# A change to a kernel

A Trainium2 kernel in raw Bass. Each change is traced through the code before it is run; then its result is given, and at the end why.

## The inputs

From the reference program:

~~~python
D_MODEL = 1024
BATCH = 1
SEQ = 512
DEPTH = 1
N_MIXERS = 2
POOL_EXPAND = 2
D_POOL = POOL_EXPAND * D_MODEL
POOL_WINDOWS = (2, 4, 8, 16)
N_POOL_GROUPS = len(POOL_WINDOWS)
POOL_GROUP = D_POOL // N_POOL_GROUPS
HEAD_DIM = 64
N_HEADS = D_MODEL // HEAD_DIM
N_KV = 4
HPG = N_HEADS // N_KV
D_ATT = N_HEADS * HEAD_DIM
D_KV = N_KV * HEAD_DIM
N_BRANCH = 3
CMP_BLOCK = 32
CMP_STRIDE = 16
CMP_HIDDEN = 4 * HEAD_DIM
SEL_BLOCK = 64
SEL_TOPN = 8
WINDOW = 256
Q_BLOCK = 64
NSA_SPLITS = (D_ATT, D_KV, D_KV, D_KV, D_KV, D_KV, D_KV, D_ATT, N_BRANCH * N_HEADS)
NSA_VALUE_SLOTS = (2, 4, 6)
D_NSA_IN = sum(NSA_SPLITS)
N_POOL_LAYERS = (DEPTH + N_MIXERS - 1) // N_MIXERS
N_NSA_LAYERS = DEPTH // N_MIXERS
DN_ALPHA = (2.0 * DEPTH) ** 0.25
DN_BETA = (8.0 * DEPTH) ** -0.25
LN_EPS = 1e-5
NEG_INF = -1e30
FORCE_SCORE = 1e9
CHUNK = 64
MIX_WIDTH = D_MODEL
CONV_W = MIX_WIDTH // 2
LRU_W = MIX_WIDTH - CONV_W
N_CONV_HEADS = 8
N_LRU_HEADS = 8
CONV_HD = CONV_W // N_CONV_HEADS
def setup_inputs(seed=0):
    out = dict(first_inputs(seed))
    for name, value in second_inputs(seed + 1).items():
        if name != "x":
            out[name + "_2"] = value
    return out
def setup_inputs(seed=0):
    import zlib
    import numpy as np
    out = dict(_drawn_inputs(seed))
    spreads = {}
    factors = {'pool_scale': 8.0,
     'norm1_g_2': 5.534,
     'conv_b_b_2': 3.409,
     'b_r_2': 21.672,
     'b_i_2': 8.0,
     'gn_a_2': 52.439,
     'gn_b_2': 59.463,
     'norm2_g_2': 25.721,
     'final_g_2': 25.55}
    for name, (base, spread) in spreads.items():
        noise = np.random.default_rng([zlib.crc32(name.encode()), seed]).standard_normal(out[name].shape)
        drawn = base * np.exp(spread * noise) if base else spread * noise
        out[name] = __import__('jax').numpy.asarray(drawn.astype(out[name].dtype))
    for name, factor in factors.items():
        out[name] = (out[name] * factor).astype(out[name].dtype)
    return out
~~~

## The kernel

This version passes the check below. Parts that the changes do not touch are left out, as marked.

~~~python
import concourse.bass as bass
from concourse import mybir
from contextlib import ExitStack
P = 128
T = 512
NT = T // P
DM = 1024
KD = DM // P
WINDOWS = (2, 4, 8, 16)
NG = len(WINDOWS)
GC = 4
PAD = 16
# ... lines 13 to 18 left out
ADA_RING = 2
GAP_BANKS = (0, 1, 4, 5, 0, 1, 4, 5)
# ... lines 21 to 28 stand in the diff
DVE_SLOT, ACT_SLOT = 88, 105
WSLOTS = 4
NIN = NG * 8
NWO = 16
NRES = 6
# ... lines 34 to 39 stand in the diff
EIGHT = 8
# ... lines 41 to 49 stand in the diff
ALPHA = 2.0 ** 0.25
LOWEST = -3.0e38
C_C, C_SCALE = 0, 8
C_CONVA, C_CONVB = 24, 36
C_CBB, C_BR, C_BI, C_LAM, C_GNA, C_GNB, NPAR = 52, 56, 60, 64, 68, 72, 76
def mixers_and_peer(nc, x, xT, par, ln_g, ln_b, w_in, w_grp, w_out, w_ada, b_ada, norm1, w_in2,
# ... lines 56 to 58 left out
    with ExitStack() as ctx:
        def sb(name, shape, dt=f32):
            return ctx.enter_context(nc.sbuf_tensor(name, shape, dt))
        def sem(name):
            return ctx.enter_context(nc.semaphore(name))
        XRES = (nc.sbuf_base + 31) // 32 * 32
        xres = sb("xres", [P, NT, DM])
        ada = sb("ada", [P, 6, DM])
        LNW = (nc.sbuf_base + 31) // 32 * 32
        lnw = sb("lnw", [P, 2, DM])
        ident = sb("ident", [P, P])
        ones = sb("ones", [P, P])
        headmean = sb("headmean", [P, P])
        pars = sb("pars", [P, NPAR])
        cact = sb("cact", [P, KD])
        invcnt = sb("invcnt", [P, PAD])
        stats = sb("stats", [P, 17])
# ... lines 76 to 78 left out
        KB = 256
        ARENA = (nc.sbuf_base + 31) // 32 * 32
        arena = sb("arena", [P, 156 * KB])
        def view(kb, n):
            at = int(kb * KB)
            return arena[:, at:at + n]
# ... lines 85 to 111 left out
        h1T_hl = parts("h1T_hl", 0, KD, T)
        wout2 = view(60, KD * DM).rearrange("p (k f) -> p k f", k=KD)
        yT = view(92, 2 * NJ * T).rearrange("p (t k f) -> p t k f", t=NT, k=2 * NJ)
        tmp = [view(108 + 2.015625 * i, T + 4) for i in range(15)]
        xrp, cx, rt, iu, den, aa, om, hh, gg, gcs, vp, ya, sqa, sqb, rn = tmp
# ... lines 117 to 122 stand in the diff
        diag = view(56, RING * P).rearrange("p (r f) -> p r f", r=RING)
        h2 = view(92, NT * DM).rearrange("p (t f) -> p t f", t=NT)
        cur = lnw[:, 1, 0:2 * NKEYS].rearrange("p (c n) -> p c n", c=2)
        cand = lnw[:, 1, 256:512].rearrange("p (a b) -> p a b", a=TOPK)
        gate, dots, acts = (lnw[:, 1, 512 + 32 * i:544 + 32 * i].rearrange("p (e n) -> p e n", e=2) for i in range(3))
        idxf = lnw[:, 1, 608:624]
        keys = view(144, HEADS * NKEYS).rearrange("p (h n) -> p h n", h=HEADS)
        h2T = lnw[:, 0, :].rearrange("p (k f) -> p k f", k=KD)
# ... lines 131 to 134 left out
        h2next = junk2 = ada[:, 1, :]
# ... lines 136 to 162 left out
        def mm_count(n):
            return n + 1 if n < NSEQ else n + 1 - NRES
# ... lines 165 to 181 left out
        ps = [ctx.enter_context(nc.psum_tensor(f"ps{i}", [P, T], f32)) for i in range(8)]
# ... lines 183 to 185 left out
        raw_arr = [sem(f"raw_arr{r}") for r in range(WSLOTS)]
        raw2_arr = [sem(f"raw2_arr{r}") for r in range(WSLOTS)]
        res_arr = [sem(f"res_arr{r}") for r in range(NRES)]
        hi_ready, lo_ready = sem("hi_ready"), sem("lo_ready")
        w_mm = sem("w_mm")
        x_hi, x_lo = sem("x_hi"), sem("x_lo")
        yin_hi_ready, yin_lo_ready = sem("yin_hi_ready"), sem("yin_lo_ready")
        h1_hi, h1_lo = sem("h1_hi"), sem("h1_lo")
        grp_arr, ntmp_in = sem("grp_arr"), sem("ntmp_in")
        ada_arr = [sem(f"ada_arr{r}") for r in range(ADA_RING)]
        bd_in, keys_in, wout2_in, wq_in, fing_in = map(sem, ("bd_in", "keys_in", "wout2_in", "wq_in", "fing_in"))
        consts = sem("consts")
        vconsts = sem("vconsts")
        cact_ready = sem("cact_ready")
        u_ready = sem("u_ready")
        z_ready = sem("z_ready")
# ... lines 202 to 208 left out
        ada_copied, ada_scaled = sem("ada_copied"), sem("ada_scaled")
        yout_mm = sem("yout_mm")
# ... lines 211 to 216 stand in the diff
        xr_copied, gg_ready, gc_copied, sig_ready, sq_ready = map(
            sem, ("xr_copied", "gg_ready", "gc_copied", "sig_ready", "sq_ready"))
        cx_ready, yb_ready, ya_ready, yT_ready = map(sem, ("cx_ready", "yb_ready", "ya_ready", "yT_ready"))
        v_ready = sem("v_ready")
        tanh_ready = sem("tanh_ready")
        om_ready, om_root = sem("om_ready"), sem("om_root")
        var_ready, row_ready, root_ready = sem("var_ready"), sem("row_ready"), sem("root_ready")
        rn_ready = sem("rn_ready")
        h2n_ready = sem("h2n_ready")
        y2_mm, y2_read, h2_ready, h2_tr, h2T_ready = map(
# ... lines 227 to 229 left out
        slot_free = sem("slot_free")
# ... lines 231 to 250 left out
        def _(sp):
# ... lines 252 to 300 left out
            sp.wait_ge(yout_mm, NT)
            load_chunk(FIRST2 + WSLOTS - 1)
            sp.dma_start(norm2g, row_on_all(norm2)).then_inc(norm2_in, 16)
            sp.wait_ge(bd_zero, 2)
            for e in range(2):
                r = slice(64 * e, 64 * e + 64)
# ... lines 307 to 318 stand in the diff
            with sp.Fori(0, NT - 1, 1) as t:
                for half in range(2):
                    sp.wait_ge(out_ready, 2 * t + half + 1)
                    c = slice(half * T, (half + 1) * T)
                    sp.dma_start(out[bass.ds(t * P, P), c], outb[:, c]).then_inc(out_stored, 16)
                sp.wait_ge(out_stored, 32 * t + 32)
                sp.sem_inc(outb_free, 1)
            sp.wait_ge(low_half, 1)
# ... lines 327 to 329 left out
        def _(pool):
# ... lines 331 to 360 left out
                    if b == 2 * PAIR0[g] + 1:
                        load_grp(g)
# ... lines 363 to 369 stand in the diff
                        pool.wait_ge(slot_free, 2 * TOPK * i + TOPK * e + n + 1)
                        pool.sem_inc(pool_go, 1)
                        if n % EIGHT == 0:
                            pool.wait_ge(idx_ready, 4 * i + 2 * e + n // EIGHT + 1)
                            pool.sem_inc(pool_go, 1)
# ... lines 375 to 378 left out
        def _(pe):
            mm = nc.tensor.matmul
# ... lines 381 to 452 left out
            for t in range(NT):
                for c in range(NWO - NRES, NWO):
                    if t == 0:
                        pe.wait_ge(lo_ready, NIN + c + 1)
                    last = wout_mm(c, t, False, c == NWO - 1)
# ... lines 458 to 468 left out
            def head_means(n):
                pe.wait_ge(vconsts, 1)
                pe.wait_ge(sq_ready, n + 1)
                if n >= 2:
# ... lines 473 to 484 stand in the diff
                    if j == 0 and s < 2:
                        pe.wait_ge(ada_copied, 2 + 4 + s + 1)
                    if j == 0 and s == GB:
                        pe.wait_ge(ada_scaled, 3)
                    chunk_mm(ps[s], hl_of(n), h1T_hl, halves=h1_lo if n == FIRST2 else None)
# ... lines 490 to 492 left out
                    if s == GR:
# ... lines 494 to 499 left out
                        mm(ps[5][:, :], lhsT=bdr[:, j, :], rhs=cx[:, 0:T], start=True, stop=True).then_inc(gates_mm, 1)
                        mm(ps[6][:, :], lhsT=bdi[:, j, :], rhs=cx[:, 0:T], start=True, stop=True).then_inc(gates_mm, 1)
            def wout2_mm(t, half, n):
                bank = ps[Y2_BANK[t] + half]
                k = W_OUT2_ORDER[n]
                last = mm(bank[:, :], lhsT=yT[:, t, k, :], rhs=wout2[:, k, half * T:(half + 1) * T],
# ... lines 506 to 512 stand in the diff
            for n in range(2):
                wout2_mm(0, 0, n)
            head_means(2 * NJ - 2)
            head_means(2 * NJ - 1)
            for n in range(2, 6):
                wout2_mm(0, 0, n)
            pe.wait_ge(gg_ready, NJ)
            for n in range(6):
                wout2_mm(0, 1, n)
            pe.wait_ge(yT_ready, 2 * NJ)
            for half in range(2):
# ... lines 524 to 531 stand in the diff
                                               src[:, k * P:(k + 1) * P], ident[:, :])
                last.then_inc(h2_tr, 1)
            def query(h, dst):
                for k in range(KD):
                    last = mm(dst, lhsT=wq[:, k, (h % HEADS) * P:(h % HEADS + 1) * P],
                              rhs=h2T[:, k, :], start=(k == 0), stop=(k == KD - 1))
                last.then_inc(q_mm, 1)
            def score(h):
                for c in range(2):
                    r = slice(DKH * c, DKH * c + DKH)
                    last = mm(score_out(h, c), lhsT=qT[r, h % 2, :], rhs=keys[r, h % HEADS, :],
                              start=True, stop=True)
                last.then_inc(score_mm, 1)
            for b in range(2):
                pe.wait_ge(h2_ready, b + 1)
                for k in range(4 * b, 4 * b + 4):
                    last = nc.tensor.transpose(ps[b][:, (k % 4) * P:(k % 4 + 1) * P],
                                               h2[:, 0, k * P:(k + 1) * P], ident[:, :])
                last.then_inc(half_tr if b == 0 else h2_tr, 1)
            pe.wait_ge(wq_in, 16)
            pe.wait_ge(keys_in, 16)
            for k in range(KD):
                if k % 4 == 0:
# ... lines 555 to 587 stand in the diff
                for n in range(TOPK):
                    pe.wait_ge(diag_ready, t * (HEADS * TOPK) + TOPK * e + n + 1)
                    for half in range(2):
                        last = mm(ps[half][:, :], lhsT=diag[:, n % RING, :],
                                  rhs=slot(n)[:, DM + half * T:DM + (half + 1) * T],
# ... lines 593 to 601 left out
                    if n == 5 and not (later and e == 0):
                        pe.wait_ge(q_copied, HEADS * t + h + 1)
                        score(h)
                    if n == 6 and h == HEADS - 1:
                        pe.wait_ge(h2n_ready, t + 1)
                        if later:
# ... lines 608 to 617 stand in the diff
                pe.wait_ge(tile_read, 2 * t + 2)
                for e in range(HEADS):
                    expert_step(t, e)
        @block.scalar
        def _(act):
# ... lines 623 to 697 left out
            for t in range(NT):
                act.wait_ge(var_ready, t + 1)
                nc.scalar.activation(stats[:, 13:14], stats[:, 13:14], ACT.Sqrt,
                                     bias=stats[:, 16:17]).then_inc(root_ready, 1)
# ... lines 702 to 714 left out
            def head_root(n, part=None):
                c = COLUMNS[part]
                act.wait_ge(norm_mm, n + 1)
                if n >= 2:
                    act.wait_ge(yT_ready, n - 1)
# ... lines 720 to 726 stand in the diff
                nc.scalar.copy(xrp[:, 3:3 + T], ps[XR][:, :]).then_inc(xr_copied, 1)
                next_hi(5 * j + XR)
                if j:
                    head_root(2 * j - 2)
                    head_root(2 * j - 1)
                act.wait_ge(w_mm, NSEQ + 5 * j + GR + 1)
# ... lines 733 to 736 left out
                for n, (dst, bias) in enumerate(((rt, C_BR), (iu, C_BI))):
                    act.wait_ge(gates_mm, 2 * j + n + 1)
                    nc.scalar.activation(dst[:, 0:T], ps[5 + n][:, :], ACT.Sigmoid,
                                         bias=pars[:, bias + j:bias + j + 1]).then_inc(sig_ready, 1)
                act.drain()
                nc.scalar.activation(aa[:, 0:T], rt[:, 0:T], ACT.Exp,
                                     scale=lrate[:, 1, j:j + 1]).then_inc(tanh_ready, 1)
# ... lines 744 to 750 stand in the diff
                nc.scalar.activation(om[:, 0:T], om[:, 0:T], ACT.Sqrt, scale=-1.0).then_inc(om_root, 1)
                next_hi(5 * j + GB)
                act.wait_ge(yb_ready, j + 1)
                if j:
                    act.wait_ge(norm_mm, 2 * j - 1)
                nc.scalar.activation(sqb[:, 0:T], gg[:, 0:T], ACT.Square).then_inc(sq_ready, 1)
# ... lines 757 to 766 stand in the diff
                    nc.scalar.copy(h2T[:, 4 * b:4 * b + 4, :],
                                   ps[bank + b][:, :].rearrange("p (k f) -> p k f", k=4)).then_inc(h2T_ready, 1)
            def copy_q(h, src, nth):
                act.wait_ge(q_mm, nth)
                nc.scalar.copy(qT[:, h % 2, :], src).then_inc(q_copied, 1)
            def copy_score(h):
                act.wait_ge(score_mm, h + 1)
                for c in range(2):
                    nc.scalar.copy(cur[:, c, :], score_out(h, c)).then_inc(score_ready, 1)
            def square_half(row, half, nth):
                if nth is not None:
                    act.wait_ge(row_ready, nth)
                c = slice(half * T, (half + 1) * T)
                nc.scalar.activation(junk2[:, c], row[:, c], ACT.Square, accum_out=stats[:, 13 + half:14 + half])
                act.drain()
                if half == 0:
                    nc.scalar.activation(stats[:, 12:13], stats[:, 13:14], ACT.Identity, scale=1.0 / DM,
                                         bias=stats[:, 15:16])
            def root_of_halves():
                act.drain()
                nc.scalar.activation(stats[:, 14:15], stats[:, 14:15], ACT.Sqrt, scale=1.0 / DM,
                                     bias=stats[:, 12:13]).then_inc(root_ready, 1)
            for half in range(2):
                square_half(xres[:, 0, :], half, NT + 1 + half)
            root_of_halves()
            for b in range(2):
                act.wait_ge(*((half_tr, 1), (h2_tr, 1))[b])
# ... lines 794 to 806 stand in the diff
                    one = slice(n, n + 1)
                    nc.scalar.activation(acts[:, parity, one], dots[:, parity, one], ACT.Gelu)
                    act.drain()
                    nc.scalar.activation(coef[:, n % 2:n % 2 + 1], acts[:, parity, one], ACT.Copy, scale=gate[:, parity, one])
                    act.drain()
                    nc.scalar.activation(diag[:, n % RING, :], ident[:, :], ACT.Copy,
                                         scale=coef[:, n % 2:n % 2 + 1]).then_inc(diag_ready, 1)
# ... lines 814 to 823 left out
                    if n == 3:
                        act.wait_ge(best_ready, step + 2)
                        nc.scalar.activation(best[:, :], best[:, :], ACT.Tanh, scale=0.5).then_inc(half_tanh, 1)
                    if n == 4 and not (late and step == 0):
                        copy_q(parity, query_out(parity), step + 3)
                    if n == 7:
                        act.wait_ge(score_mm, step + 3)
                        for c in range(2):
                            nc.scalar.copy(cur[:, c, :], score_out(parity, c)).then_inc(score_ready, 1)
# ... lines 833 to 846 stand in the diff
            with act.Fori(LATER // 2, STEPS // 2, 1) as i:
                act.reg_alu(place, i, 3, ALU.bitwise_and)
                act.reg_alu(nth, i, 2, ALU.logical_shift_right)
                tile = act.snap(nth, min_val=0, max_val=NT - 1)
                with act.If_eq(place, 2):
                    act.wait_ge(h2_tr, tile + 1)
# ... lines 853 to 859 stand in the diff
            square_half(outb, 0, 3 * NT + 1)
            square_half(outb, 1, 3 * NT + 2)
# ... lines 862 to 864 left out
            nc.scalar.activation(lastb[:, T:], lastb[:, T:], ACT.Copy, scale=stats[:, 14:15]).then_inc(high_half, 1)
# ... lines 866 to 868 left out
        def _(dve):
            tt, ts, stt = nc.vector.tensor_tensor, nc.vector.tensor_scalar, nc.vector.scalar_tensor_tensor
# ... lines 871 to 1066 left out
            def par(col, j):
                return pars[:, col + j:col + j + 1]
            def head_norm(n, part=None):
                j, c = n // 2, COLUMNS[part]
                tiles = slice(c.start // P, c.stop // P)
                y, gn, k = (gg, C_GNB, NJ + j) if n % 2 == 0 else (ya, C_GNA, j)
                dve.wait_ge(rn_ready, n + 1 if part != 1 else n + 3)
                r = root_of(n)[:, c]
                nc.vector.reciprocal(r, r)
                dve.drain()
# ... lines 1077 to 1083 stand in the diff
                for half in range(2):
                    c = slice(half * T, (half + 1) * T)
                    dve.wait_ge(y2_mm, half + 1)
                    last = tt(xtmp[:, c], ps[half][:, :], ada[:, 2, c], ALU.mult)
                    dve.drain()
                    tt(row[:, c], row[:, c], xtmp[:, c], ALU.add).then_inc(row_ready, 1)
                last.then_inc(y2_read, 1)
# ... lines 1091 to 1096 left out
            for j in range(NJ):
# ... lines 1098 to 1103 left out
                for k in range(1, 4):
                    dve.drain()
                    last = stt(c, xrp[:, k:k + T], pars[:, w + k:w + k + 1], c, ALU.mult, ALU.add)
                last.then_inc(cx_ready, 1)
                next_lo(5 * j + 3)
                if j:
                    head_norm(2 * j - 2)
                    head_norm(2 * j - 1)
                next_lo(5 * j + 4)
                dve.wait_ge(tanh_ready, 2 * j + 2)
                a, o = aa[:, 0:T], om[:, 0:T]
                u, h, y = iu[:, 0:T], hh[:, 0:T], gg[:, 0:T]
                ts(o, o, 0.0, None, ALU.min).then_inc(om_ready, 1)
                tt(u, u, c, ALU.mult)
                dve.drain()
                stt(u, a, 1.0, u, ALU.add, ALU.mult)
# ... lines 1120 to 1133 stand in the diff
                dve.drain()
                nc.vector.tensor_tensor_scan(h, a, u, 0.0, ALU.mult, ALU.add)
                dve.drain()
# ... lines 1137 to 1146 stand in the diff
                if piece < 2:
                    c = slice(piece * T, (piece + 1) * T)
                    dve.wait_ge(y2_mm, 2 * t + piece + 1)
                    last = tt(xtmp[:, c], ps[Y2_BANK[t] + piece][:, :], ada[:, 2, c], ALU.mult)
                    if piece == 1:
                        last.then_inc(y2_read, 1)
                if piece == 2:
                    dve.drain()
                    tt(row, row, xtmp, ALU.add).then_inc(row_ready, 1)
                if piece == 3:
# ... lines 1157 to 1167 stand in the diff
                dve.drain()
                if piece == 0:
                    nc.vector.max(topv[:, c, 0:8], row)
# ... lines 1171 to 1297 left out
            def output(t, piece):
# ... lines 1299 to 1307 left out
                elif piece < 4:
                    dve.drain()
                    last = tt(outb[:, c], outb[:, c], xres[:, t, c], ALU.add)
                    if piece == 3 or isinstance(t, int):
                        last.then_inc(row_ready, 1)
                else:
                    if piece == 4:
                        dve.wait_ge(fing_in, 16)
# ... lines 1316 to 1325 stand in the diff
                    for n in range(TOPK):
                        dve.wait_ge(arr[n % RING], step * (16 * TOPK // RING) + 16 * (n // RING + 1))
                        urow = slot(n)[:, 0:DM]
                        nc.vector.tensor_tensor_reduce(
                            out=urow, in0=urow, in1=rows, scale=1.0, scalar=0.0, op0=ALU.mult,
                            op1=ALU.add, accum_out=dots[:, e, n:n + 1]).then_inc(dots_done, 1)
                        if n < 4:
                            pair_piece(n + 1)
                        elif n < 8:
                            index_piece(n - 4, 1 - e)
                        if n == 7:
                            dve.wait_ge(half_tanh, step + 2)
                            dve.sem_inc(vec_go, 1)
                            gate_piece(0, 1 - e)
                        if n == 8:
                            gate_piece(1, 1 - e)
                        if n == 9:
                            dve.wait_ge(score_ready, 2 * step + 6)
                            dve.sem_inc(vec_go, 1)
                        if 9 <= n < 15:
                            key_piece((n - 9) // 3, (n - 9) % 3)
                        if n == 15:
                            pair_piece(0)
                        if done is not None and (e, n) in beside:
# ... lines 1350 to 1359 stand in the diff
            inside, place, before = (dve.alloc_register(r) for r in ("inside", "place", "before"))
            with dve.Fori(LATER // 2, STEPS // 2, 1) as i:
                dve.reg_alu(place, i, 2, ALU.logical_shift_right)
                dve.reg_alu(before, place, -1, ALU.add)
# ... lines 1364 to 1379 left out
def kernel(**inputs):
# ... lines 1381 to 1387 left out
    def k_major(w):
        return w.reshape(-1, P, w.shape[-1]).transpose(1, 0, 2).reshape(P, -1)
    w_in = a["pool_w_in"][0].reshape(KD, P, 2, NG, GC, P)
    w_in = w_in.transpose(3, 2, 4, 1, 0, 5).reshape(NG, 2 * GC, P, DM)
    w_in2 = a["w_in_2"][0].reshape(KD, P, 5, NJ, P)
    w_in2 = w_in2[:, :, [3, 4, 1, 2, 0]].transpose(3, 2, 1, 0, 4).reshape(NJ, 5, P, DM)
    w_ada = a["w_ada_2"][0].reshape(2, ADA_K, P, NPAIR, ADA_W).transpose(3, 0, 2, 1, 4).reshape(2 * NPAIR, P, ADA_K * ADA_W)
    arrays = {
# ... lines 1396 to 1405 left out
        "w_out": a["pool_w_out"][0].reshape(8, 2, P, 2, T).transpose(3, 0, 2, 1, 4).reshape(NWO, P, DM),
        "w_ada": w_ada,
        "b_ada": a["b_ada_2"][0], "norm1": a["norm1_g_2"][0],
        "w_in2": w_in2,
        "w_r": a["w_r_2"][0].reshape(NJ, 2, 64, 64).transpose(1, 2, 0, 3),
        "w_i": a["w_i_2"][0].reshape(NJ, 2, 64, 64).transpose(1, 2, 0, 3),
        "w_out2": k_major(a["w_out_2"][0]), "norm2": a["norm2_g_2"][0],
        "w_q": k_major(a["w_q_2"][0]),
        "keysT": a["sub_keys_2"][0].transpose(1, 3, 0, 2).reshape(P, HEADS * NKEYS),
        "experts": np.concatenate([a["expert_u_2"][0], a["expert_v_2"][0]], axis=1),
        "final_g": a["final_g_2"],
    }
    nc = bacc.Bacc("TRN2", target_bir_lowering=False, num_devices=1)
# ... lines 1419 to 1427 left out
~~~

## The check

Each version is built for the chip and then run in the instruction-level simulator with its race detector on. The run must end, and the outputs must be finite and agree with the reference within bounds. A version can fail by a data race, a semaphore race, a deadlock, NaN or inf, wrong values, a read of memory that it has not written, or a refusal by the build. The simulator fills memory that was never written with NaN and refuses most reads of bytes that still belong to an earlier tile.

## Change 1, to the kernel above

~~~diff
--- before.py
+++ after.py
@@ -21,8 +21,7 @@
 GAP_SUMS = (4, 5, 6, 7, 10, 11, 8, 9)
 EARLY = 4
 W_OUT2_ORDER = (0, 1, 2, 4, 5, 6, 7, 3)
-LATE2 = 10
-LATE_SLOTS = tuple(range(8, 40, 2)) + tuple(range(39, 49))
+LATE_SLOTS = tuple(s for s in range(4, 76) if s % 3)
 Y2_BANK = (0, 2, 4, 2)
 FETCH = 128
 WARM = 11
@@ -34,6 +33,9 @@
 NSEQ = NIN + NWO - NRES
 FIRST2 = NIN + NWO
 NJ = 4
+LAST = NJ - 1
+NSPLIT = 5 * LAST + 2
+REST = T - P
 XR, GR, GCT, XA, GB = range(5)
 HEADS = 8
 TOPK = 16
@@ -41,9 +43,10 @@
 NKEYS = 128
 DKH = 64
 RING = 8
-PLACES = (32, 40, 48, 108, 116, 124, 132, 148)
-LATER = 4
+PLACES = (108, 116, 124, 132, 32, 148, 40, 48)
+LATER = 6
 STEPS = NT * HEADS
+REST_MEAN = 9
 SLOTS = HEADS * TOPK
 LN_EPS = 1e-5
 EPS = 1e-6
@@ -117,6 +120,13 @@
         bdr = view(140, NJ * P).rearrange("p (j f) -> p j f", j=NJ)
         bdi = view(142, NJ * P).rearrange("p (j f) -> p j f", j=NJ)
         xtmp = view(140, DM)
+        w_last = {GCT: view(148, DM), XA: view(152, DM), GB: view(52, DM)}
+        h1_first = view(56, KD * P).rearrange("p (k t) -> p k t", k=KD)
+        h1_rest = view(40, KD * REST).rearrange("p (k t) -> p k t", k=KD)
+        gc1 = sqa1 = lnw[:, 1, 640:640 + REST]
+        vp1 = ada[:, 1, 0:REST + 2]
+        rn1 = ada[:, 1, 0:REST]
+        ya1 = ada[:, 1, 512:512 + REST]
         wq = view(0, KD * DM).rearrange("p (k f) -> p k f", k=KD)
         outb = view(76, DM)
         lastb = view(80, DM)
@@ -211,6 +221,8 @@
         h1_ready, h1_tr = sem("h1_ready"), sem("h1_tr")
         lam_exp, lam_one, lam_ln, lrate_ready = map(sem, ("lam_exp", "lam_one", "lam_ln", "lrate_ready"))
         bd_zero = sem("bd_zero")
+        last_in = {s: sem(f"last_in{s}") for s in (GCT, XA, GB)}
+        h1_whole = sem("h1_whole")
         pads2 = sem("pads2")
         gates_mm = sem("gates_mm")
         norm_mm = sem("norm_mm")
@@ -307,12 +319,16 @@
                 sp.dma_start(bdr[r, :, r], w_r[e, :, :, :]).then_inc(bd_in, 16)
                 sp.dma_start(bdi[r, :, r], w_i[e, :, :, :]).then_inc(bd_in, 16)
             sp.dma_start(keys.rearrange("p h n -> p (h n)"), keysT).then_inc(keys_in, 16)
-            for n in range(FIRST2 + WSLOTS, FIRST2 + 5 * NJ):
+            for n in range(FIRST2 + WSLOTS, FIRST2 + NSPLIT):
                 load_chunk(n)
                 if n == FIRST2 + 6:
                     sp.wait_ge(h1_tr, 2 * NT)
                     sp.dma_start(wout2.rearrange("p k f -> p (k f)"), w_out2).then_inc(wout2_in, 16)
-            sp.wait_ge(w_mm, mm_count(FIRST2 + 5 * NJ - 1))
+            for s, after in ((GB, 5 * LAST - 1), (GCT, 5 * LAST), (XA, 5 * LAST)):
+                sp.wait_ge(w_mm, mm_count(FIRST2 + after))
+                sp.dma_start(w_last[s], w_in2[LAST, s, :, :]).then_inc(last_in[s], 16)
+            sp.wait_ge(w_mm, mm_count(FIRST2 + NSPLIT - 1))
+            sp.wait_ge(h1_whole, 2)
             sp.dma_start(wq.rearrange("p k f -> p (k f)"), w_q).then_inc(wq_in, 16)
             sp.wait_ge(h2_ready, NT + 1)
             sp.dma_start(fing, row_on_all(final_g)).then_inc(fing_in, 16)
@@ -363,7 +379,13 @@
             pool.wait_ge(yout_mm, NT)
             nc.gpsimd.memset(bdr, 0.0).then_inc(bd_zero, 1)
             nc.gpsimd.memset(bdi, 0.0).then_inc(bd_zero, 1)
-            pool.wait_ge(w_mm, mm_count(FIRST2 + 5 * NJ - 1))
+            pool.wait_ge(h1_lo, 2)
+            nc.gpsimd.tensor_tensor(h1_first, h1T_hl[:, :, 0, 0:P].bitcast(f32), h1T_hl[:, :, 1, 0:P].bitcast(f32),
+                                    ALU.add).then_inc(h1_whole, 1)
+            pool.wait_ge(w_mm, mm_count(FIRST2 + 5 * LAST - 1))
+            nc.gpsimd.tensor_tensor(h1_rest, h1T_hl[:, :, 0, P:T].bitcast(f32), h1T_hl[:, :, 1, P:T].bitcast(f32),
+                                    ALU.add).then_inc(h1_whole, 1)
+            pool.wait_ge(w_mm, mm_count(FIRST2 + NSPLIT - 1))
             with pool.Fori(0, STEPS // 2, 1) as i:
                 for e in range(2):
                     for n in range(TOPK):
@@ -473,12 +495,25 @@
                     pe.wait_ge(rn_ready, n - 1)
                 if n % 2:
                     pe.wait_ge(sig_ready, n + 1)
-                mm(ps[7 - n % 2][:, :], lhsT=headmean[:, :], rhs=(sqb if n % 2 == 0 else sqa)[:, 0:T],
+                c = slice(0, P if n == 2 * LAST + 1 else T)
+                mm(ps[7 - n % 2][:, c], lhsT=headmean[:, :], rhs=(sqb if n % 2 == 0 else sqa)[:, c],
                    start=True, stop=True).then_inc(norm_mm, 1)
+            def last_mm(s, h1, ks):
+                for k in ks:
+                    part = mm(ps[s][:, 0:h1.shape[-1]], lhsT=w_last[s][:, k * P:(k + 1) * P], rhs=h1[:, k, :],
+                              start=k == 0, stop=k == KD - 1)
+                if ks[-1] == KD - 1:
+                    part.then_inc(w_mm, 1)
             read_by = {XR: xr_copied, GR: gg_ready, GCT: gc_copied, XA: v_ready, GB: ya_ready}
             for j in range(NJ):
                 for s in range(5):
                     n = FIRST2 + 5 * j + s
+                    if j == LAST and s >= GCT:
+                        pe.wait_ge(last_in[s], 16)
+                        pe.wait_ge(h1_whole, 1)
+                        pe.wait_ge(read_by[s], j)
+                        last_mm(s, h1_first, range(KD))
+                        continue
                     pe.wait_ge(lo_ready, n + 1)
                     if j:
                         pe.wait_ge(read_by[s], j)
@@ -506,7 +541,7 @@
                           start=n == 0, stop=n == KD - 1)
                 if n == KD - 1:
                     last.then_inc(y2_mm, 1)
-            pe.sem_inc(slot_free, RING)
+            pe.sem_inc(slot_free, RING - 3)
             pe.wait_ge(yT_ready, 2 * NJ - 2)
             pe.wait_ge(wout2_in, 16)
             pe.wait_ge(xr_copied, NJ)
@@ -524,8 +559,8 @@
                 for n in range(6, 8):
                     wout2_mm(0, half, n)
             pe.wait_ge(gc_copied, NJ)
-            for n in range(5):
-                wout2_mm(1, 0, n)
+            pe.wait_ge(h1_whole, 2)
+            last_mm(GCT, h1_rest, range(6))
             def transpose_h2(src, bank):
                 for k in range(KD):
                     last = nc.tensor.transpose(ps[bank + k // 4][:, (k % 4) * P:(k % 4 + 1) * P],
@@ -555,33 +590,30 @@
                     pe.wait_ge(h2T_ready, k // 4 + 1)
                 last = mm(ps[0][:, 0:P], lhsT=wq[:, k, 0:P], rhs=h2T[:, k, :], start=(k == 0), stop=(k == KD - 1))
             last.then_inc(q_mm, 1)
+            last_mm(GCT, h1_rest, range(6, 7))
             pe.wait_ge(q_copied, 1)
-            pe.wait_ge(rn_ready, 2 * NJ + 2)
+            pe.wait_ge(rn_ready, 2 * NJ + 1)
             score(0)
+            last_mm(GCT, h1_rest, range(7, KD))
             query(1, ps[1][:, 0:P])
-            wout2_mm(1, 0, 5)
             pe.wait_ge(v_ready, NJ)
-            for n in range(2):
-                wout2_mm(1, 1, n)
+            last_mm(XA, h1_rest, range(KD))
             pe.wait_ge(q_copied, 2)
             pe.wait_ge(score_ready, 2)
             score(1)
-            for n in range(2, 6):
-                wout2_mm(1, 1, n)
-            pe.wait_ge(yT_ready, 2 * NJ + 2)
-            for half in range(2):
-                for n in range(6, 8):
-                    wout2_mm(1, half, n)
+            pe.wait_ge(ya_ready, NJ)
+            last_mm(GB, h1_rest, range(2))
+            pe.wait_ge(w_mm, NSEQ + 5 * NJ + 2)
+            pe.sem_inc(slot_free, 1)
+            last_mm(GB, h1_rest, range(2, KD))
             pe.wait_ge(score_ready, 4)
             query(2, query_out(2))
-            pe.wait_ge(ya_ready, NJ)
-            for n in range(2):
-                wout2_mm(2, 0, n)
+            pe.wait_ge(w_mm, NSEQ + 5 * NJ + 3)
+            pe.sem_inc(slot_free, 2)
             pe.wait_ge(q_copied, 3)
             score(2)
-            for n in range(2, 2 * KD - LATE2):
-                wout2_mm(2, 0, n)
-            later_products = [(2 + i // (2 * KD), i // KD % 2, i % KD) for i in range(2 * KD - LATE2, 4 * KD)]
+            later_products = [(1, half, n) for ns in (range(6), range(6, KD)) for half in range(2) for n in ns]
+            later_products += [(t, half, n) for t in (2, 3) for half in range(2) for n in range(KD)]
             pe.sem_inc(tile_read, 2)
             def expert_step(t, e, later=False):
                 h = e + 2
@@ -608,10 +640,22 @@
                             pe.wait_ge(y2_read, 4)
                         transpose_h2(h2next, 2)
                     if later and TOPK * e + n in LATE_SLOTS:
-                        k = LATE_SLOTS.index(TOPK * e + n)
-                        if k == LATE2:
+                        product = later_products[LATE_SLOTS.index(TOPK * e + n)]
+                        if product == (1, 0, 0):
+                            pe.wait_ge(gc_copied, NJ + 1)
+                        if product == (1, 1, 0):
+                            pe.wait_ge(v_ready, NJ + 1)
+                        if product == (1, 0, 6):
+                            pe.wait_ge(yT_ready, 2 * NJ + 2)
+                        if product == (2, 0, 0):
+                            pe.wait_ge(ya_ready, NJ + 1)
+                        if product == (3, 0, 0):
                             pe.wait_ge(y2_read, 2)
-                        wout2_mm(*later_products[k])
+                        wout2_mm(*product)
+                    if later and TOPK * e + n == REST_MEAN:
+                        pe.wait_ge(sq_ready, 2 * NJ + 1)
+                        pe.wait_ge(sig_ready, 2 * NJ)
+                        mm(ps[5][:, 0:REST], lhsT=headmean[:, :], rhs=sqa1, start=True, stop=True).then_inc(norm_mm, 1)
             for e in range(HEADS):
                 expert_step(0, e, later=True)
             with pe.Fori(1, NT, 1) as t:
@@ -720,7 +764,7 @@
                 nc.scalar.activation(root_of(n)[:, c], ps[7 - n % 2][:, c], ACT.Sqrt,
                                      bias=stats[:, 15:16]).then_inc(rn_ready, 1)
             def next_hi(i):
-                if i + 3 < 5 * NJ:
+                if i + 3 < NSPLIT:
                     hi_part(FIRST2 + i + 3)
             for j in range(NJ):
                 act.wait_ge(w_mm, NSEQ + 5 * j + XR + 1)
@@ -744,7 +788,8 @@
                 nc.scalar.activation(om[:, 0:T], rt[:, 0:T], ACT.Tanh,
                                      scale=lrate[:, 0, j:j + 1]).then_inc(tanh_ready, 1)
                 act.wait_ge(w_mm, NSEQ + 5 * j + GCT + 1)
-                nc.scalar.copy(gcs[:, 0:T], ps[GCT][:, :]).then_inc(gc_copied, 1)
+                ca = slice(0, P if j == LAST else T)
+                nc.scalar.copy(gcs[:, ca], ps[GCT][:, ca]).then_inc(gc_copied, 1)
                 next_hi(5 * j + GCT)
                 next_hi(5 * j + XA)
                 act.wait_ge(om_ready, j + 1)
@@ -757,10 +802,10 @@
                 act.wait_ge(ya_ready, j + 1)
                 if j:
                     act.wait_ge(norm_mm, 2 * j)
-                nc.scalar.activation(sqa[:, 0:T], ya[:, 0:T], ACT.Square).then_inc(sq_ready, 1)
-            for part in range(2):
-                head_root(2 * NJ - 2, part)
-                head_root(2 * NJ - 1, part)
+                nc.scalar.activation(sqa[:, ca], ya[:, ca], ACT.Square).then_inc(sq_ready, 1)
+            head_root(2 * NJ - 2, 0)
+            head_root(2 * NJ - 1, 0)
+            head_root(2 * NJ - 2, 1)
             def copy_h2T(nth, bank):
                 act.wait_ge(h2_tr, nth)
                 for b in range(2):
@@ -794,13 +839,24 @@
                 nc.scalar.copy(h2T[:, 4 * b:4 * b + 4, :],
                                ps[b][:, :].rearrange("p (k f) -> p k f", k=4)).then_inc(h2T_ready, 1)
             copy_q(0, ps[0][:, 0:P], 1)
+            act.wait_ge(w_mm, NSEQ + 5 * NJ + 1)
+            nc.scalar.copy(gc1, ps[GCT][:, 0:REST]).then_inc(gc_copied, 1)
             copy_q(1, ps[1][:, 0:P], 2)
             copy_score(1)
             act.wait_ge(best_ready, 1)
             nc.scalar.activation(best[:, :], best[:, :], ACT.Tanh, scale=0.5).then_inc(half_tanh, 1)
             copy_q(0, query_out(0), 3)
-            late_rows = {(1, 0): 1, (2, 2): 2, (3, 8): 3}
-            late_root = (3, 9)
+            late_rows = {34: 1, 57: 2, 80: 3}
+            late_roots = {35: (1, 1), 81: (2, 3)}
+            def rest_square():
+                act.wait_ge(ya_ready, NJ + 1)
+                nc.scalar.activation(sqa1, ya1, ACT.Square).then_inc(sq_ready, 1)
+            def rest_root():
+                act.wait_ge(norm_mm, 2 * NJ + 1)
+                act.wait_ge(ya_ready, NJ + 1)
+                nc.scalar.activation(rn1, ps[5][:, 0:REST], ACT.Sqrt, bias=stats[:, 15:16]).then_inc(rn_ready, 1)
+            def copy_h2_ahead(row):
+                nc.scalar.copy(h2next, row).then_inc(h2n_ready, 1)
             def act_step(step, parity, place=None, tile=None, late=False):
                 for n in range(TOPK):
                     act.wait_ge(dots_done, step * TOPK + n + 1)
@@ -833,14 +889,26 @@
                     if place is not None and (parity, n) == (1, 10):
                         with act.If_eq(place, 2):
                             copy_h2T(tile + 2, 2)
-                    if late and (step, n) in late_rows:
-                        t = late_rows[step, n]
+                    at = TOPK * step + n if late else None
+                    if at == REST_MEAN - 2:
+                        rest_square()
+                    if at == REST_MEAN + 1:
+                        rest_root()
+                    if late and at in late_rows:
+                        t = late_rows[at]
                         act.wait_ge(row_ready, NT + 2 + t)
                         nc.scalar.activation(junk2, xres[:, t, :], ACT.Square, accum_out=stats[:, t - 1:t])
-                    if late and (step, n) == late_root:
+                    if late and at in late_roots:
+                        low, high = late_roots[at]
                         act.drain()
-                        nc.scalar.activation(stats[:, 0:NT - 1], stats[:, 0:NT - 1], ACT.Sqrt, scale=1.0 / DM,
-                                             bias=stats[:, 15:16]).then_inc(root_ready, NT - 1)
+                        nc.scalar.activation(stats[:, low - 1:high], stats[:, low - 1:high], ACT.Sqrt, scale=1.0 / DM,
+                                             bias=stats[:, 15:16]).then_inc(root_ready, high - low + 1)
+                    if at == 82:
+                        act.wait_ge(h2_tr, 1)
+                        act.wait_ge(h2_ready, 3)
+                        copy_h2_ahead(h2[:, 1, :])
+                    if at == 90:
+                        copy_h2T(2, 2)
             for e in range(LATER):
                 act_step(e, e % 2, late=True)
             place, nth, ahead = (act.alloc_register(r) for r in ("place", "nth", "ahead"))
@@ -853,7 +921,7 @@
                     act.sem_inc(act_go, 1)
                     act.reg_alu(ahead, nth, 1, ALU.add)
                     act.reg_alu(ahead, ahead, NT - 1, ALU.min)
-                    nc.scalar.copy(h2next, h2[:, act.snap(ahead, min_val=0, max_val=NT - 1), :]).then_inc(h2n_ready, 1)
+                    copy_h2_ahead(h2[:, act.snap(ahead, min_val=0, max_val=NT - 1), :])
                 for parity in range(2):
                     act_step(i * 2 + parity, parity, place, tile)
             nc.scalar.activation(stats[:, 11:12], stats[:, 15:16], ACT.Sqrt)
@@ -1077,7 +1145,7 @@
                 stt(yT[:, tiles, k, :], y[:, c].rearrange("p (t f) -> p t f", f=P), par(gn, j),
                     r.rearrange("p (t f) -> p t f", f=P), ALU.mult, ALU.mult).then_inc(yT_ready, 1)
             def next_lo(i):
-                if i < 5 * NJ:
+                if i < NSPLIT:
                     lo_part(FIRST2 + i)
             def first_h2():
                 row, hrow = xres[:, 0, :], h2[:, 0, :]
@@ -1120,14 +1188,17 @@
                 next_lo(5 * j + 5)
                 dve.wait_ge(w_mm, NSEQ + 5 * j + XA + 1)
                 dve.wait_ge(gc_copied, j + 1)
-                tt(vp[:, 2:2 + T], gcs[:, 0:T], ps[XA][:, :], ALU.mult).then_inc(v_ready, 1)
-                dve.drain()
+                n = P if j == LAST else T
+                tt(vp[:, 2:2 + n], gcs[:, 0:n], ps[XA][:, 0:n], ALU.mult).then_inc(v_ready, 1)
+                dve.drain()
+                if j == LAST:
+                    nc.vector.tensor_copy(vp1[:, 0:2], vp[:, n:n + 2])
                 w = C_CONVA + 3 * j
-                ca = ya[:, 0:T]
-                ts(ca, vp[:, 0:T], pars[:, w:w + 1], None, ALU.mult)
+                ca = ya[:, 0:n]
+                ts(ca, vp[:, 0:n], pars[:, w:w + 1], None, ALU.mult)
                 for k in range(1, 3):
                     dve.drain()
-                    stt(ca, vp[:, k:k + T], pars[:, w + k:w + k + 1], ca, ALU.mult, ALU.add)
+                    stt(ca, vp[:, k:k + n], pars[:, w + k:w + k + 1], ca, ALU.mult, ALU.add)
                 next_lo(5 * j + 6)
                 dve.wait_ge(om_root, j + 1)
                 tt(u, u, o, ALU.mult)
@@ -1137,10 +1208,10 @@
                 dve.wait_ge(gg_ready, j + 1)
                 tt(y, y, h, ALU.mult).then_inc(yb_ready, 1)
                 dve.wait_ge(w_mm, NSEQ + 5 * j + GB + 1)
-                tt(ca, ca, ps[GB][:, :], ALU.mult).then_inc(ya_ready, 1)
-            for part in range(2):
-                head_norm(2 * NJ - 2, part)
-                head_norm(2 * NJ - 1, part)
+                tt(ca, ca, ps[GB][:, 0:n], ALU.mult).then_inc(ya_ready, 1)
+            head_norm(2 * NJ - 2, 0)
+            head_norm(2 * NJ - 1, 0)
+            head_norm(2 * NJ - 2, 1)
             first_h2()
             def h2_piece(t, piece):
                 row, hrow = xres[:, t, :], h2[:, t, :]
@@ -1157,11 +1228,36 @@
                     dve.drain()
                     tt(hrow, row, ada[:, 4, :], ALU.mult)
                 if piece == 4:
-                    if t == 1:
-                        dve.wait_ge(root_ready, 3 * NT)
-                        nc.vector.reciprocal(stats[:, 0:NT - 1], stats[:, 0:NT - 1])
+                    if t < 3:
+                        low, high = ((0, 1), (1, 3))[t - 1]
+                        dve.wait_ge(root_ready, 2 * NT + 1 + high)
+                        nc.vector.reciprocal(stats[:, low:high], stats[:, low:high])
                     dve.drain()
                     stt(hrow, hrow, stats[:, t - 1:t], ada[:, 3, :], ALU.mult, ALU.add).then_inc(h2_ready, 1)
+            def rest_piece(piece):
+                w = C_CONVA + 3 * LAST
+                if piece == 0:
+                    dve.wait_ge(gc_copied, NJ + 1)
+                    dve.wait_ge(w_mm, NSEQ + 5 * NJ + 2)
+                    tt(vp1[:, 2:2 + REST], gc1, ps[XA][:, 0:REST], ALU.mult).then_inc(v_ready, 1)
+                if piece == 1:
+                    dve.drain()
+                    ts(ya1, vp1[:, 0:REST], pars[:, w:w + 1], None, ALU.mult)
+                if piece in (2, 3):
+                    k = piece - 1
+                    dve.drain()
+                    stt(ya1, vp1[:, k:k + REST], pars[:, w + k:w + k + 1], ya1, ALU.mult, ALU.add)
+                if piece == 4:
+                    dve.drain()
+                    dve.wait_ge(w_mm, NSEQ + 5 * NJ + 3)
+                    tt(ya1, ya1, ps[GB][:, 0:REST], ALU.mult).then_inc(ya_ready, 1)
+                if piece == 5:
+                    dve.wait_ge(rn_ready, 2 * NJ + 2)
+                    nc.vector.reciprocal(rn1, rn1)
+                if piece == 6:
+                    dve.drain()
+                    stt(yT[:, 1:NT, LAST, :], ya1.rearrange("p (t f) -> p t f", f=P), par(C_GNA, LAST),
+                        rn1.rearrange("p (t f) -> p t f", f=P), ALU.mult, ALU.mult).then_inc(yT_ready, 1)
             cf = cand.rearrange("p a b -> p (a b)")
             def key_piece(c, piece):
                 row = cur[:, c, :]
@@ -1316,10 +1412,10 @@
                         inverse_root(14, t + 3 * NT + 1)
                     stt(outb[:, c], outb[:, c], stats[:, 14:15], fing[:, c], ALU.mult, ALU.mult).then_inc(out_ready, 1)
             beside = {(0, 0): (0, 1), (0, 8): (2, 3), (1, 8): (4, 5)}
-            late_h2 = {(0, 9): (1, 0), (0, 11): (1, 1), (0, 13): (1, 2), (0, 15): (1, 3),
-                       (1, 4): (2, 0), (1, 14): (2, 1), (2, 0): (2, 2), (2, 3): (2, 3),
-                       (2, 12): (3, 0), (3, 4): (3, 1), (3, 5): (3, 2), (3, 7): (3, 3),
-                       (3, 10): (1, 4), (3, 12): (2, 4), (3, 14): (3, 4)}
+            late_rest = {0: 0, 1: 1, 2: 2, 3: 3, 4: 4, 12: 5, 13: 6}
+            late_h2 = {20: (1, 0), 29: (1, 1), 30: (1, 2), 31: (1, 3), 38: (1, 4),
+                       42: (2, 0), 53: (2, 1), 54: (2, 2), 55: (2, 3), 66: (3, 0), 77: (3, 1), 78: (3, 2), 79: (3, 3),
+                       84: (2, 4), 86: (3, 4)}
             def two_steps(s0, rows, done=None, first=None, late=False):
                 for e in range(2):
                     step = s0 + e
@@ -1350,10 +1446,13 @@
                             with dve.If_eq(first, 0):
                                 for piece in beside[e, n]:
                                     output(done, piece)
-                        if late and (step, n) in late_h2:
-                            h2_piece(*late_h2[step, n])
+                        if late and TOPK * step + n in late_rest:
+                            rest_piece(late_rest[TOPK * step + n])
+                        if late and TOPK * step + n in late_h2:
+                            h2_piece(*late_h2[TOPK * step + n])
             two_steps(0, h2[:, 0, :], late=True)
             two_steps(2, h2[:, 0, :], late=True)
+            two_steps(4, h2[:, 0, :], late=True)
             dve.drain()
             nc.vector.tensor_copy(h2cur, h2[:, 0, :])
             dve.drain()
~~~

### Trace

1. The diff in order.
- Constants: LATE_SLOTS becomes the numbers 4..75 not divisible by 3. NSPLIT=17, REST=384, PLACES reordered, LATER=6, REST_MEAN=9.
- Views: w_last at 148, 152 and 52 KB; h1_first at 56; h1_rest at 40. gc1/sqa1 sit in lnw row 1 at 640:1024; vp1, rn1 and ya1 sit in ada row 1.
- Semaphores: last_in, h1_whole.
- SP: loads stop at chunk 16, then three w_last loads, then wq after h1_whole 2.
- Pool: two adds of hi and lo.
- PE: the last GCT, XA and GB products split into 128 and 384 columns. slot_free is given as 5+1+2. Tile 1's output products move into expert slots, and a rest mean goes to ps[5].
- ACT: gc1 copy, rest_square, rest_root, rows and roots at flat slots, h2next copy at 82.
- DVE: narrowed last j, rest_piece, new late_rest and late_h2 tables, a third late two_steps.

2. w_mm counts. For n at or above NSEQ, mm_count(FIRST2+i) = NSEQ+i+1. The j loop ends at NSEQ+20, since last_mm over range(KD) increments once for each of three chunks. The rest parts give NSEQ+21 (GCT), +22 (XA) and +23 (GB). ACT's `NSEQ + 5 * NJ + 1`, DVE's +2 and +3, and PE's own +2 and +3 match these.

3. Do the ring slots overwrite live weights or h1? Each place is 8 KB. Place 5 (148-156) covers w_last GCT and XA, place 6 (40-48) covers h1_rest, and place 7 (48-56) covers h1_rest and w_last GB. PE gives 5 slots first, a sixth after w_mm reaches +22, and two more after +23. Both extra grants follow the last reader. wq (0-32) overwrites h1T_hl and waits for `h1_whole, 2` and chunk 16. The weight staging addresses of phase 2 are in left-out lines, so w_last against chunks 15 and 16 is not decided here.

4. rn_ready and yT_ready. Six roots come from the j loop, then (6,0)=7, (7,0)=8, (6,1)=9 and rest_root=10. head_norm waits for 7, 8 and 9, and rest_piece(5) for 10. yT_ready runs 7, 8, 9 and then 10 by rest_piece(6); product (1,0,6) waits for 10. W_OUT2_ORDER puts k=7 and k=3 last, so the first six products of tile 1 read nothing of yT from the rest. Counts agree.

5. The rest chain in expert slots. DVE pieces 0..4 follow slots 0..4, the last giving ya_ready 5. ACT's rest_square at 7 waits for that, giving sq_ready 9. PE at slot 9 waits for `sq_ready, 2 * NJ + 1` = 9, and ACT's rest_root at slot 10 waits for norm_mm 9. DVE piece 5 follows slot 12 and needs rn_ready 10, from ACT slot 10. Every wait points to an earlier slot, so this part moves.

6. Is vp1's history safe? DVE writes `vp1[:, 0:2]` = ada[:, 1, 0:2] at j == LAST. Then first_h2 increments row_ready, and ACT runs `square_half(xres[:, 0, :], half, NT + 1 + half)`, whose output is `junk2[:, c]`, with `h2next = junk2 = ada[:, 1, :]`. For half 0 that covers columns 0:512, the two saved columns included. rest_piece(0) writes only vp1[:, 2:], and piece 1 reads vp1[:, 0:REST]. The two history values of tokens 128 and 129 are therefore squares of x. The accesses are ordered by row_ready and the later handshakes, so this is a wrong finite value rather than a race.

7. When are tile 1's products ready? later_products begins (1,0,0..5), (1,1,0..5), (1,0,6), (1,0,7), (1,1,6), (1,1,7). LATE_SLOTS has index 2m at 4+3m and index 2m+1 at 5+3m. There are 48 slots and 16+32=48 products, so the lists fit. (1,0,7) is index 13, m=6, slot 23. (1,1,7) is index 15, slot 26.

8. Who waits on them? wout2_mm increments y2_mm only at `n == KD - 1`. Tile 0 gives 2, (1,0,7) gives 3 and (1,1,7) gives 4. DVE's late_h2 has `20: (1, 0)`, and h2_piece(1, 0) runs `dve.wait_ge(y2_mm, 2 * t + piece + 1)` = 3. The question is whether PE can reach slot 23 while DVE stands after slot 20.
- PE at slot 23 first runs `pe.wait_ge(diag_ready, t * (HEADS * TOPK) + TOPK * e + n + 1)` = 0+16+7+1 = 24.
- ACT issues the diag for slot 23 only after `act.wait_ge(dots_done, step * TOPK + n + 1)` = 24.
- DVE has issued the reductions of slots 0..20, so dots_done is at most 21. The next reduction stands behind the wait on its queue, which is strict FIFO (the Trainium skill, PSUM page, "Engine vs sequencer instructions").
So DVE needs y2_mm 3, PE needs diag_ready 24, ACT needs dots_done 24, and DVE supplies dots 22..24 only after the wait. The cycle is closed.

9. Could another increment break it? All y2_mm increments are in wout2_mm. Tile 1's calls before the expert loop were removed: the block `wout2_mm(1, half, n)` and its neighbours are deleted. Previously those calls stood before expert_step, which let (0, 9): (1, 0) pass. No printed increment remains that could supply the third count.

10. The other entries, for comparison. (1,1) at 29 needs slot 26. (2,0) at 42 needs index 23, slot 38. (2,1) at 53 needs index 31, slot 50. (3,0) at 66 needs index 39, slot 62. (3,1) at 77 needs index 47, slot 74. All follow their producer; only the entry at 20 comes before it, by three slots.

11. Roots: low and high for t=1 are (0,1), waiting for root_ready 2NT+2, and for t=2 (1,3), waiting for 2NT+4. ACT increments by 1 and then 2. These agree, with DVE 38 after ACT 35 and DVE 84 after ACT 81.

12. Weighing. Two faults are found. The overwritten history columns would give wrong values, but only in outputs stored later. The wait at DVE slot 20 is met first and holds on every schedule, because it depends on counts alone. The forecast is that the run stops with DVE, PE and ACT waiting on each other.

Verdict before the run: it deadlocks (chance of passing: 3 in 100).

### Result

The version deadlocked.

~~~text
DeadlockException: Deadlock detected!
simulate(): machine quiescent with 44 timeline(s) still parked — deadlock:
  core 0 I-223: parked on SemWait { wait: SyncWait { sync_type: semaphore, id: 198, ant_name: Some("h2_ready"), wait_mode: sem_ge_imm, wait_value: Some(5), wait_reg: None }, receive_overhead_ns: 0 }
  core 0 I-2855: parked on SemWait { wait: SyncWait { sync_type: semaphore, id: 222, ant_name: Some("diag_ready"), wait_mode: sem_ge_imm, wait_value: Some(22), wait_reg: None }, receive_overhead_ns: 29 }
  core 0 I-4789: parked on SemWait { wait: SyncWait { sync_type: semaphore, id: 221, ant_name: Some("dots_done"), wait_mode: sem_ge_imm, wait_value: Some(22), wait_reg: None }, receive_overhead_ns: 8 }
[cut]
~~~

## Trying a fix

Step 8 holds: PE lacks `diag_ready` 22 and ACT `dots_done` 22, since entry 20 presumably holds DVE (cut) at `y2_mm` 3, first given in slot 23. The entry must follow slot 23. Step 6's history copy must follow ACT's squares but precede the ring's reuse of `vp`.

~~~diff
--- before.py
+++ after.py
@@ -1192,6 +1192,4 @@
                 tt(vp[:, 2:2 + n], gcs[:, 0:n], ps[XA][:, 0:n], ALU.mult).then_inc(v_ready, 1)
                 dve.drain()
-                if j == LAST:
-                    nc.vector.tensor_copy(vp1[:, 0:2], vp[:, n:n + 2])
                 w = C_CONVA + 3 * j
                 ca = ya[:, 0:n]
@@ -1214,4 +1212,7 @@
             head_norm(2 * NJ - 2, 1)
             first_h2()
+            dve.wait_ge(root_ready, 2 * NT + 1)
+            nc.vector.tensor_copy(vp1[:, 0:2], vp[:, P:P + 2])
+            dve.drain()
             def h2_piece(t, piece):
                 row, hrow = xres[:, t, :], h2[:, t, :]
@@ -1414,5 +1415,5 @@
             beside = {(0, 0): (0, 1), (0, 8): (2, 3), (1, 8): (4, 5)}
             late_rest = {0: 0, 1: 1, 2: 2, 3: 3, 4: 4, 12: 5, 13: 6}
-            late_h2 = {20: (1, 0), 29: (1, 1), 30: (1, 2), 31: (1, 3), 38: (1, 4),
+            late_h2 = {27: (1, 0), 29: (1, 1), 30: (1, 2), 31: (1, 3), 38: (1, 4),
                        42: (2, 0), 53: (2, 1), 54: (2, 2), 55: (2, 3), 66: (3, 0), 77: (3, 1), 78: (3, 2), 79: (3, 3),
                        84: (2, 4), 86: (3, 4)}
~~~

At slot 27 the DVE has already supplied the 24 dots that PE's slot 23 needs, so `y2_mm` 3 can arrive. The moved copy follows both squares through `root_ready` 2 * NT + 1 and precedes the indices that let Pool refill `vp`'s bytes. The counts of `row_ready` and `root_ready` stay as they were. The risk is a left-out writer of `vp` or of `ada` row 1, or a race beyond slot 21 that the deadlock hid. Chance of passing: 83 in 100.

The patched version passed the check.

The run confirms that both edits together pass; it was not on a chip, and neither hunk was tried alone. The patch cures the cycle and moves the history copy past the squares, giving up only the early places of both. Key 27 is not the only choice: key 23 already runs after that slot's reduction, so by the printed counts the free keys 23 to 28 would do. That `vp` stays intact until the copy leans on left-out lines.

## Why change 1 failed

The deciding rule is the code's own counts, with each queue kept in order; the Trainium skill's page "PSUM — Partial Sum Buffer" says that matmuls start in program order. Before the change, tile 1's products were issued ahead of `expert_step`. A chip would hang too. For the history columns, order between engines prevents a race but does not preserve a value: nothing may write over it before its last read.

The trace in hindsight. The forecast was right. Step 8 decided it, with steps 7 and 9 supplying slot 23 and the missing third increment. PE and ACT park two slots earlier than the slot that step 8 follows, on the same cycle. Step 10's slots 26, 38, 50, 62 and 74 recount correctly.

The second fault, in step 6, was never run to a result of its own. The patched version avoids it by copying the two columns after ACT's squares. Step 3 left the staging addresses open because of left-out lines; the patched version leaves them as they were, and the check passed with them.

To carry over. When products move into numbered slots of a loop shared by several engines, compute the slot of each product that increments a semaphore, and check that the consumer's wait does not stand before the work that this slot itself needs from the consumer.
